# A change to a kernel

A Trainium2 kernel in Tile. Each change is traced through the code before it is run; then its result is given, and at the end why.

## The inputs

From the reference program:

~~~python
D_MODEL = 1024
BATCH = 1
SEQ = 256
DEPTH = 2
N_META = 16
RMS_EPS = 1e-6
CONV_WIDTH = 4
SSD_HEADS = 16
SSD_HEAD_DIM = 64
SSD_WIDTH = SSD_HEADS * SSD_HEAD_DIM
SSD_GROUPS = 2
SSD_HEADS_PER_GROUP = SSD_HEADS // SSD_GROUPS
SSD_STATE = 128
SSD_CHUNK = 128
SSD_CONV_DIM = SSD_WIDTH + 2 * SSD_GROUPS * SSD_STATE
LRU_WIDTH = D_MODEL
LRU_HEADS = 16
LRU_BLOCK = LRU_WIDTH // LRU_HEADS
LRU_C = 8.0
PROJ_COLS = SSD_WIDTH + SSD_CONV_DIM + SSD_HEADS + 2 * LRU_WIDTH
MIX_WIDTH = SSD_WIDTH + LRU_WIDTH
POOL_WINDOWS = (2, 4, 8, 16)
POOL_GROUPS = len(POOL_WINDOWS)
POOL_GROUP_DIM = D_MODEL // POOL_GROUPS
POOL_MAX_WINDOW = 16
MOE_GROUPS = 4
MOE_EXPERTS_PER_GROUP = 4
MOE_EXPERTS = MOE_GROUPS * MOE_EXPERTS_PER_GROUP
MOE_TOP_K = 2
D_EXPERT = D_MODEL // 2
N_EVEN = (DEPTH + 1) // 2
N_ODD = DEPTH // 2
kernel_name = "hybrid_ssd_rglru_pool_hmoe_meta"
~~~

The reference program's inputs, by name, type and shape:

~~~text
x: float32 [1, 256, 1024]
meta_tokens: float32 [16, 1024]
norm_final: float32 [1024]
mix_norm_even: float32 [1, 1024]
w_in: float32 [1, 1024, 4624]
ssd_conv_w: float32 [1, 4, 1536]
ssd_conv_b: float32 [1, 1536]
ssd_dt_bias: float32 [1, 16]
ssd_a_log: float32 [1, 16]
ssd_d: float32 [1, 16]
ssd_norm: float32 [1, 1024]
lru_conv_w: float32 [1, 4, 1024]
lru_conv_b: float32 [1, 1024]
lru_w_a: float32 [1, 16, 64, 64]
lru_b_a: float32 [1, 1024]
lru_w_x: float32 [1, 16, 64, 64]
lru_b_x: float32 [1, 1024]
lru_lambda: float32 [1, 1024]
w_out: float32 [1, 2048, 1024]
mix_norm_odd: float32 [1, 1024]
pool_w: float32 [1, 4, 256, 256]
pool_b: float32 [1, 1024]
pool_scale: float32 [1, 1024]
ffn_norm: float32 [2, 1024]
router_group_w: float32 [2, 1024, 4]
router_group_b: float32 [2, 4]
router_expert_w: float32 [2, 1024, 16]
router_expert_b: float32 [2, 16]
expert_w_gate: float32 [2, 16, 1024, 512]
expert_w_up: float32 [2, 16, 1024, 512]
expert_w_down: float32 [2, 16, 512, 1024]
~~~

## The kernel

This version passes the check below. Parts that the changes do not touch are left out, as marked.

~~~python
from contextlib import ExitStack
import concourse.bass as bass
import concourse.tile as tile
from concourse import mybir
from concourse._compat import with_exitstack
from concourse.masks import make_identity
F32 = mybir.dt.float32
F32R = mybir.dt.float32r
I32 = mybir.dt.int32
AF = mybir.ActivationFunctionType
ALU = mybir.AluOpType
AX = mybir.AxisListType
D = 1024
KD = 8
NMETA = 16
T = 272
TOK = [(0, 16), (16, 128), (144, 128)]
NH = 16
NG = 4
NJ = 4
NE = 16
DE = 512
CAP = 64
RES0 = 3
COLD = 6060
# ... lines 26 to 31 left out
RANK = -200
SLACK = 60
EPS = 1e-6
NHS = 17
HSW = KD * T
TINY = 1.1754943508222875e-38
MARKS = None
def fr(ap):
    return ap.bitcast(F32R)
def ff(ap):
    return ap.bitcast(F32)
class Op:
    __slots__ = ("i", "prio", "eng", "fn", "dur", "func", "preds", "succs", "left", "tiles", "est", "start", "end",
                 "phase", "bytes", "what", "sig", "port")
class Program:
    FUNC_SETS = {"Exp": "e", "Tanh": "esg", "Silu": "s", "Gelu_apprx_tanh": "g", "Sqrt": "q"}
    def __init__(self, nc):
        self.nc = nc
        self.ops = []
        self.access = {}
        self.bufs = {}
        self.first = {}
        self.direct = False
        self.rank = 0
        self.phase = "start"
        self.barriers = []
        self.filler = None
    def tile(self, pool, shape, dtype, tag, bufs, name=None):
        ap = pool.tile(shape, dtype, tag=tag, name=name or tag, bufs=bufs)
        self.bufs[ap.tensor.name] = (tag, bufs)
        return ap
    def engine(self, eng, key):
        prog = self
        class Proxy:
            engine = eng
            def __getattr__(self, method):
                call = getattr(eng, method)
                def record(*a, **k):
                    if prog.direct:
                        return call(*a, **k)
                    out = k["out"] if "out" in k else a[0]
                    writes = [out] + ([k["accum_out"]] if k.get("accum_out") is not None else [])
                    skip = 0 if "out" in k else 1
                    reads = [v for v in list(a[skip:]) + [v for n, v in k.items() if n not in ("out", "accum_out")]
# ... lines 76 to 84 left out
        return Proxy()
    def region(self, ap):
        dims = [tuple(d) for d in ap.ap]
        step = dims[0][0]
        p0, f0 = divmod(ap.offset, step)
        return p0, p0 + dims[0][1], f0, f0 + sum(s * (n - 1) for s, n in dims[1:]) + 1
    @staticmethod
    def cols(ap):
        n = 1
        for _, m in list(ap.ap)[1:]:
            n *= m
        return n
    def in_psum(self, ap):
        return self.bufs.get(ap.tensor.name, ("",))[0] in ("ps", "wm")
    def cost(self, key, method, out, reads, k):
        n = self.cols(out)
        ps_ = any(self.in_psum(r) for r in reads) or self.in_psum(out)
        m = max([n] + [self.cols(r) for r in reads])
        scal = sum(isinstance(k.get(w), bass.AP) for w in ("scale", "bias", "scalar", "scalar1"))
        scal += sum(self.cols(r) == 1 for r in reads if n > 1) if not scal else 0
        if method == "dma_start":
            dims = [tuple(d) for d in (reads[0] if out.tensor.name in self.bufs else out).ap]
            row = dims[-1][1] if dims[-1][0] == 1 else 1
            total = 1
            for _, q in dims:
                total *= q
            return max(total * 4, total // row * 160) / (405.0 if row >= 512 else 358.0)
        if key == "PE":
            passes, per = (1, 1 if n >= 256 else 4) if reads[0].dtype == F32R else (2, 2)
            if method == "transpose":
                passes, per = 1, 2
            share = {64: 2, 32: 4, 16: 4}.get(out.ap[0][1], 1)
            return passes * max(n * per / 2.4 / share, self.cols(reads[0]) / 1.2) + 2
        if key == "A":
            return (51 if ps_ else 94) + m / 1.2 + 93 * (scal + (k.get("accum_out") is not None))
        if method == "memset":
            return 35 + 0.84 * m if key == "G" else 7 + 1.04 * m
        if key == "V":
            if method == "reciprocal":
                return 69 + 6.25 * m
            if method in ("tensor_scalar", "tensor_copy"):
                return 66 + (1.04 if ps_ else 0.52) * m + 61 * scal
            return 68 + 1.042 * m + 61 * scal
        if method in ("affine_select", "iota"):
            return 170 + 0.57 * m
        return 176 + m * 3.33 if method in ("tensor_scalar", "tensor_copy") else 148 + 2.1 * m
    def port(self, key, method, out, reads):
        wide = [r for r in reads if self.cols(r) > 1 and not self.in_psum(r)]
        if key == "G":
            return method in ("tensor_tensor", "tensor_scalar")
        return key == "V" and (len(wide) > 1 or (method in ("tensor_scalar", "tensor_copy") and len(wide) == 1
                                                 and not self.in_psum(out)))
    def fill(self, fn):
        op = Op()
        op.i, op.eng, op.fn, op.phase = -1, None, fn, "fill"
        self.filler = op
    def add(self, key, fn, reads, writes, dur, func=None):
# ... lines 142 to 146 left out
        op.bytes = 0
        op.port = False
        op.sig = getattr(self, "sig", None)
        if MARKS is not None:
# ... lines 151 to 154 left out
            op.what = "%s:%d" % (f.f_code.co_name, f.f_lineno)
        for ap, w in [(r, False) for r in reads] + [(x, True) for x in writes]:
            name = ap.tensor.name
            if name not in self.bufs:
                continue
            psum = self.bufs[name][0] in ("ps", "wm")
            reg = (0, 128, 0, 1 << 30) if psum else self.region(ap)
            seen = self.access.setdefault(name, [])
            keep = []
# ... lines 164 to 172 left out
            if name not in op.tiles:
                op.tiles.append(name)
            self.first.setdefault(name, op.i)
        self.ops.append(op)
        return op
    def barrier(self, fn):
        op = Op()
        op.i, op.eng, op.fn, op.dur, op.func = len(self.ops), None, fn, 0, None
        op.prio, op.preds, op.succs, op.tiles, op.phase, op.bytes = op.i, set(), [], [], self.phase, 0
        self.ops.append(op)
        self.barriers.append(op)
    LAT = {"PE": 230, "A": 120, "V": 120, "G": 120, "SP": 1000}
    def order(self, spare=99, slack=SLACK):
        ops = self.ops
        uses = {}
        for op in ops:
# ... lines 189 to 192 left out
            for t in op.tiles:
                uses[t] = uses.get(t, 0) + 1
        ends = {t: 0 for t in uses}
        by_tag = {}
        for t in sorted(uses, key=lambda t: self.first[t]):
            by_tag.setdefault(self.bufs[t][0], []).append(t)
        free = {}
# ... lines 200 to 213 left out
        last = 0
# ... lines 215 to 219 left out
        def admit(op):
            if op.eng == "SP":
                return
            if op.i > limit:
                parked.append(op)
            else:
                ready[op.eng].append(op)
# ... lines 227 to 347 left out
    def issue(self):
        self.direct = True
        names = []
        for op in self.order():
            r = op.fn()
            if MARKS is not None and r is not None and hasattr(r, "ins"):
                MARKS.append((r.ins.name, op))
# ... lines 355 to 364 left out
):
    nc = tc.nc
    prog = Program(nc)
    V, A, G, PE, SP = (prog.engine(e, k) for e, k in (
        (nc.vector, "V"), (nc.scalar, "A"), (nc.gpsimd, "G"), (nc.tensor, "PE"), (nc.sync, "SP")))
    const = ctx.enter_context(tc.tile_pool(name="const", bufs=1))
    hsp = ctx.enter_context(tc.tile_pool(name="hsp", bufs=NHS))
    bp = ctx.enter_context(tc.tile_pool(name="bp", bufs=1))
    psp = ctx.enter_context(tc.tile_pool(name="psp", bufs=7, space=bass.MemoryType.PSUM))
    def ps(name):
        return prog.tile(psp, [128, 512], F32, "ps", 7, name)
    def one(name, shape, dt=F32):
        return prog.tile(const, shape, dt, name, 1, name)
    def b4(name):
        return prog.tile(bp, [128, 1024], F32, "b4", 7, name)
    def b2(name):
        return prog.tile(bp, [128, 512], F32, "b2", 4, name)
    def b1(name):
        return prog.tile(bp, [128, T], F32, "b1", 6, name)
    def mark(name):
        prog.phase = name
    def dump(name, ap):
        if dbg is not None and name in dbg:
            SP.dma_start(out=dbg[name], in_=ap)
    live = [0]
    def hs(name):
        assert live[0] < NHS, name
        live[0] += 1
        return prog.tile(hsp, [128, HSW], F32, "hs", NHS, name)
    def hs_free(n=1):
        live[0] -= n
    pieces = {}
    wq = []
    def cols_piece(src, c0, parts=1):
        def load():
            t = hs("w")
            v = t[:, : KD * 256].rearrange("p (k f) -> p k f", f=256)
            n = KD // parts
            for i in range(parts):
                SP.dma_start(
                    out=v[:, i * n:(i + 1) * n, :],
                    in_=src[i * n * 128:(i + 1) * n * 128, c0:c0 + 256].rearrange("(k p) f -> p k f", p=128),
                )
            return v
        return load
    ends = []
    def slab_end(t, n=1):
        w = t.shape[1]
        for j in range(n):
            e, k, c = len(ends) // 8, len(ends) // 4 % 2, len(ends) % 4
            dst = t[:, w - 128 * (j + 1):w - 128 * j]
            SP.dma_start(out=dst, in_=expert_w_up[0, e].rearrange("(p k) f -> p k f", k=KD)[
                :, 6 + k, c * 128:(c + 1) * 128])
            ends.append(dst)
        if len(ends) == 16:
            pieces[("u", 0, 0, 3)] = [[ends[8 * e_ + 4 * k_:8 * e_ + 4 * k_ + 4] for k_ in range(2)] for e_ in range(2)]
    def gu_piece(w, l, p, q):
        def load():
            t = hs("w")
            v = t[:, : 4 * 512].rearrange("p (e k f) -> p e k f", e=2, f=512)
            SP.dma_start(out=v, in_=w[l, 2 * p:2 * p + 2].rearrange("e (p k) f -> p e k f", k=KD)[
                :, :, 2 * q:2 * q + 2, :])
            if (l, p) == (0, 1) and len(ends) < 9:
                slab_end(t)
            return [v[:, 0], v[:, 1]]
        return load
    expert_w = dict(g=expert_w_gate, u=expert_w_up)
    def early_gu(l, kind):
        parts = []
        for e in range(2):
            v = b4("ew").rearrange("p (k f) -> p k f", f=512)
            SP.dma_start(out=v, in_=expert_w[kind][l, e].rearrange("(p k) f -> p k f", k=KD)[:, 6:8, :])
            parts.append(v)
        pieces[(kind, l, 0, 3)] = parts
    def dn_rows(p):
        return p < 7
    def dn_cols(l, p):
        c = [(256 * q, 256) for q in range(4)]
        return c[:3] + [(768, 128), (896, 128)] if (l, p) == (1, 7) else c
    def dn_row_piece(l, p, j):
        def load():
            t = hs("w")
            v = t[:, : 2 * D].rearrange("p (e f) -> p e f", e=2)
            SP.dma_start(out=v, in_=expert_w_down[l, 2 * p:2 * p + 2, (j // 2) * 256:(j // 2) * 256 + 256, :].rearrange(
                "e (p i) f -> p e i f", i=2)[:, :, j % 2, :])
            if (l, p) == (0, 0):
                slab_end(t)
            return v
        return load
    def dn_piece(l, p, c0, n):
        def load():
            t = hs("w")
            v = t[:, : 8 * n].rearrange("p (e j f) -> p e j f", e=2, f=n)
            SP.dma_start(out=v.rearrange("p e j f -> p (e j) f"),
                         in_=expert_w_down[l, 2 * p:2 * p + 2, :, c0:c0 + n].rearrange(
                             "e (j p) f -> p (e j) f", p=128))
            return v
        return load
    def gain_piece():
        t = hs("gfin")[:, 0:D]
        SP.dma_start(out=t, in_=norm_final.partition_broadcast(128))
        return t
    def pool_piece():
        t = hs("w")
        v = t[:, : 8 * 256].rearrange("p (k f) -> p k f", f=256)
        SP.dma_start(out=v, in_=pool_w[0].rearrange("g (k p) f -> p (g k) f", p=128))
        return v
# ... lines 472 to 492 left out
                    wq.append((("d", l, p, c[0]), dn_piece(l, p, *c)))
            if l == 0 and p == 6:
                wq.append((("pool",), pool_piece))
    wpos = [0]
    RES = [0]
    def pump(reserve=None, most=99):
        reserve = RES[0] if reserve is None else reserve
        while wpos[0] < len(wq) and live[0] < NHS - reserve and most > 0:
            most -= 1
            key, fn = wq[wpos[0]]
            pieces[key] = fn()
            wpos[0] += 1
    ident = one("ident", [128, 128], F32)
    identr = one("identr", [128, 128], F32R)
    ones = one("ones", [128, 128], F32)
    mle = one("mle", [128, 128], F32)
    mgt = one("mgt", [128, 128], F32)
    mgtr = one("mgtr", [16, 16], F32R)
    onesr = one("onesr", [128, 128], F32R)
    mltr = one("mltr", [128, 128], F32R)
    mlt0 = one("mlt0", [16, 128], F32R)
    quarters = one("quarters", [128, 16], F32)
    least = one("least", [128, 4, 4], F32)
    iota64 = one("iota64", [128, CAP], F32)
    first16 = one("first16", [128, 1], F32)
    prm_a = one("prm_a", [128, 108], F32)
    prm_b = one("prm_b", [128, 72], F32)
    gain_e = one("gain_e", [128, 2, KD], F32)
    dtb = one("dtb", [128, NH], F32)
    alog = one("alog", [128, NH], F32)
    dsk16 = one("dsk16", [128, NH], F32)
    dsk = one("dsk", [128, KD], F32)
    rw = one("rw", [128, 2, KD, 20], F32)
    rb = one("rb", [128, 2, 20], F32)
    hT = one("hT", [128, KD, T], F32)
    eps_t = one("eps_t", [128, 1], F32)
    def softplus(dst, v, n):
        t = b1("sp")
        av, y, s, s2, q = (t[:, i * n:i * n + n] for i in range(5))
        V.scalar_tensor_tensor(av, v, -1.0, v, op0=ALU.mult, op1=ALU.max)
        A.activation(y, av, AF.Exp, scale=-1.0)
        V.tensor_scalar(s, y, 2.0, None, op0=ALU.add)
        V.reciprocal(s, s)
        V.tensor_tensor(s, s, y, op=ALU.mult)
        V.tensor_tensor(s2, s, s, op=ALU.mult)
        V.tensor_scalar(q, s2, 1.0 / 15.0, None, op0=ALU.mult)
        for c in (13, 11, 9, 7, 5, 3):
            V.scalar_tensor_tensor(q, q, 1.0 / c, s2, op0=ALU.add, op1=ALU.mult)
        V.scalar_tensor_tensor(s, q, 1.0, s, op0=ALU.add, op1=ALU.mult)
        V.tensor_scalar(av, v, 0.0, None, op0=ALU.max)
        V.scalar_tensor_tensor(dst, s, 2.0, av, op0=ALU.mult, op1=ALU.add)
    def mixer0():
        SPLIT_IN = [(0, 4, A, V), (4, 2, A, V), (6, 2, A, G)]
        SPLIT_OUT = [(0, 4, A, V), (4, 2, A, V), (6, 2, A, G)]
        plans = {}
        NST = 26
        def split_bufs():
            return tuple(fr(b4(t)).rearrange("p (k f) -> p k f", k=4) for t in ("wh", "wl"))
        def split_part(step, parts, k0, n, eh, el):
            w = pieces[("s", step)][:, k0:k0 + n, :]
            wh, wl = (t[:, k0 % 4:k0 % 4 + n, :] for t in parts[k0 // 4])
            if eh is A:
                A.copy(wh, w)
            elif eh is not None:
                eh.tensor_scalar(wh, w, 1.0, None, op0=ALU.mult)
            if el is not None:
                return el.tensor_tensor(wl, w, ff(wh), op=ALU.subtract)
        def split_half(step, h):
            parts = plans.setdefault(step, [])
            parts.append(split_bufs())
            for k0, n, eh, el in SPLIT_IN if step < 18 else SPLIT_OUT:
                if k0 // 4 == h:
                    split_part(step, parts, k0, n, eh, el)
            if h:
                hs_free()
        def project_k(step, k, outs, xh, xl, cols=(0, 1)):
            wh, wl = plans[step][k // 4]
            for m in cols:
                ms_ = slice(m * 128, (m + 1) * 128)
                o = outs[m][:, :T]
                PE.matmul(o, wh[:, k % 4, ms_], xh[:, k, :], start=(k == 0), stop=False)
                PE.matmul(o, wh[:, k % 4, ms_], xl[:, k, :], start=False, stop=False)
                PE.matmul(o, wl[:, k % 4, ms_], xh[:, k, :], start=False, stop=(k == KD - 1))
            if k % 4 == 3 and step + 1 < NST and cols[0] == 0:
                split_half(step + 1, k // 4)
        def project(step, xh, xl):
            outs = [ps("pj"), ps("pj")]
            for cols in ((0,), (1,)) if step == NST - 1 else ((0, 1),):
                for k in range(KD):
                    project_k(step, k, outs, xh, xl, cols)
            return outs
# ... lines 584 to 590 left out
        SP.dma_start(out=pm, in_=mix_norm_even.rearrange("j (t p) -> (j t) p", p=128))
        prog.add("G", lambda: make_identity(nc, ident), [], [ident], 500)
        G.memset(ones, 1.0)
        jk = hs("jk")
# ... lines 595 to 597 left out
        pump(6, 1)
        wdt = b1("wdt")[:, :128].rearrange("p (k c) -> p k c", k=KD)
        pa = mts[:108, D:D + 128]
        pb = mts[:72, D + 128:D + 256]
        prm = []
        for dst, srcs in ((pa, (ssd_conv_w[0], ssd_conv_b, ssd_norm, lru_conv_w[0], lru_conv_b)), (None, ()),
# ... lines 604 to 610 left out
            for src in srcs:
                n = src.shape[0] * src.shape[1] // 128
                prm.append((dst[r:r + n, :], src.rearrange("j (t p) -> (j t) p", p=128)))
                r += n
        for l in range(2):
            prm.append((gain_e[:, l, :], ffn_norm[l].rearrange("(p k) -> p k", k=KD)))
            prm.append((rw[:, l, :, 0:4], router_group_w[l].rearrange("(k p) c -> p k c", p=128)))
            prm.append((rw[:, l, :, 4:20], router_expert_w[l].rearrange("(k p) c -> p k c", p=128)))
            prm.append((rb[:, l, 0:4], router_group_b[l].partition_broadcast(128)))
            prm.append((rb[:, l, 4:20], router_expert_b[l].partition_broadcast(128)))
        while prm:
            for _ in range(5):
                if prm:
                    dst, src = prm.pop(0)
                    SP.dma_start(out=dst, in_=src)
            pump(4, 1)
        mlt = b1("mlt")[:, :128]
        for t, cmp, sgn in ((mle, ALU.is_ge, 1), (mlt, ALU.is_gt, 1), (mgt, ALU.is_gt, -1)):
            G.affine_select(out=t, in_=ones, pattern=[[sgn, 128]], compare_op=cmp, fill=0.0, base=0,
                            channel_multiplier=-sgn)
        G.affine_select(out=least, in_=ones[:, 0:16].rearrange("p (a b) -> p a b", a=4),
                        pattern=[[1, 4], [-1, 4]], compare_op=ALU.is_gt, fill=0.0, base=0, channel_multiplier=0)
        G.tensor_tensor(quarters, ident[:, 0:16], ident[:, 32:48], op=ALU.add)
        for c in (64, 96):
            G.tensor_tensor(quarters, quarters, ident[:, c:c + 16], op=ALU.add)
        G.tensor_scalar(least, least, -TINY, None, op0=ALU.mult)
        G.affine_select(out=first16, in_=ones[:, 0:1], pattern=[[0, 1]], compare_op=ALU.is_gt, fill=0.0, base=16,
                        channel_multiplier=-1)
        G.tensor_scalar(identr, ident, 1.0, None, op0=ALU.mult)
        G.tensor_scalar(mgtr, mgt[:16, :16], 1.0, None, op0=ALU.mult)
        G.tensor_scalar(onesr, ones, 1.0, None, op0=ALU.mult)
        G.tensor_scalar(mltr, mlt, 1.0, None, op0=ALU.mult)
        G.memset(ff(mlt0), 0.0)
        for c in (0, 32):
            G.tensor_scalar(mlt0[:, c:c + 16], mlt[:16, 0:16], 1.0, None, op0=ALU.mult)
        G.iota(iota64, pattern=[[1, CAP]], base=1, channel_multiplier=0, allow_small_or_imprecise_dtypes=True)
        toks = [mt, xs[:, 0, :], xs[:, 1, :]]
        V.memset(eps_t, EPS)
        ss = one("ss", [128, 4], F32)
        rs = one("rs", [128, 3], F32)
        sq = one("sq0", [128, 3], F32)
        xh = one("xh0", [128, 3], F32)
        s0 = one("s0", [16, 2], F32)
        V.memset(ss, 1.0)
        A.activation(rs[:, 0:1], eps_t, AF.Sqrt)
        wb = prog.tile(psp, [128, 512], F32, "wm", 1, "wm")
        prog.fill(lambda: nc.tensor.transpose(wb[:, 0:128], ident, ident))
        A.activation(jk[:, 0:D], toks[1], AF.Square, accum_out=ss[:, 1:2])
        V.scalar_tensor_tensor(jk[:, D:D + 512], toks[2][:, 512:D], 1.0, toks[2][:, 512:D], op0=ALU.mult,
# ... lines 660 to 673 left out
        for i in (1, 2):
            for h in range(2):
                raw[i, h] = ps("raw")
                for j in range(4):
                    k = 4 * h + j
                    PE.transpose(raw[i, h][:, j * 128:(j + 1) * 128], toks[i][:, k * 128:(k + 1) * 128], ident)
        pmt = ps("pmt")
        for k in range(KD):
            PE.transpose(pmt[:, k * 16:k * 16 + 16], mt[:, k * 128:(k + 1) * 128], ident[:16, :16])
        mne = one("mne", [128, KD], F32)
        PE.transpose(pmt[:, 128:136], pm, ident[:8, :8])
        A.copy(mne, pmt[:, 128:136])
        def evac(e, i, h):
            dst = hT[:, 4 * h:4 * h + 4, 128 * i - 112:128 * i + 16]
            src = raw[i, h].rearrange("p (k t) -> p k t", k=4)
            return e.copy(dst, src) if e is A else e.tensor_copy(dst, src)
        evac(V, 1, 0)
        evac(A, 1, 1)
# ... lines 692 to 694 left out
        def normed(i, h, e):
            sl = slice(512 * h, 512 * h + 512)
            dst, src = (xm[:, sl], mt[:, sl]) if i == 0 else (xn[:, i - 1, sl], toks[i][:, sl])
            r = rs[:16, 0:1] if i == 0 else rs[:, i:i + 1]
            if e is A:
                A.activation(dst, src, AF.Copy, scale=r)
            else:
                V.tensor_scalar(dst, src, r, None, op0=ALU.mult)
# ... lines 703 to 713 left out
        def produce(k):
            b = ps("xn")
            kk = slice(k * 128, (k + 1) * 128)
            for i in (1, 2):
                PE.transpose(b[:, 128 * i - 112:128 * i + 16], xn[:, i - 1, kk], ident)
            PE.transpose(b[:, 0:16], xm[:, kk], ident[:16, :16])
            A.activation(Xh[:, k, :], b[:, :T], AF.Copy, scale=mne[:, k:k + 1])
            V.scalar_tensor_tensor(Xl[:, k, :], b[:, :T], mne[:, k:k + 1], ff(Xh[:, k, :]),
                                   op0=ALU.mult, op1=ALU.subtract)
        for k in range(KD + 2):
# ... lines 724 to 728 left out
            if k >= 2:
                project_k(0, k - 2, outs0, Xh, Xl)
        A.copy(hT[:, :, 0:16], pmt[:, 0:128].rearrange("p (k t) -> p k t", k=KD))
        hs_free()
        hs_free(3)
# ... lines 734 to 742 left out
        def conv_params():
            pt = ps("pt")
            PE.transpose(pt[:, :108], pa, ident[:108, :108])
            V.tensor_copy(prm_a, pt[:, :108])
        def params():
            pt = ps("pt")
            PE.transpose(pt[:, :72], pb, ident[:72, :72])
            V.tensor_copy(prm_b, pt[:, :72])
            V.tensor_copy(dsk[0:64, :], dsk16[0:64, 0::2])
# ... lines 752 to 760 left out
        def router_params():
            for l in range(2):
                V.tensor_tensor(rw[:, l], rw[:, l],
                                prm_b[:, 56 + 8 * l:64 + 8 * l, None].to_broadcast([128, KD, 20]), op=ALU.mult)
        st = {}
        def conv(pso, dst, w, b, t):
            A.activation(dst, pso[:, :T], AF.Identity, scale=w[:, 3, t:t + 1], bias=b[:, t:t + 1])
            for j in (1, 2, 3):
                V.scalar_tensor_tensor(dst[:, j:], pso[:, :T - j], w[:, 3 - j, t:t + 1], dst[:, j:],
                                       op0=ALU.mult, op1=ALU.add)
        silu_pend = []
        def flush_silu():
            while silu_pend:
                ap = silu_pend.pop(0)
                A.activation(ap, ap, AF.Silu)
        def post(step, outs):
            if step <= 5:
# ... lines 778 to 782 left out
            elif step <= 9:
                for m in range(2):
                    A.copy(st["z"][:, 2 * (step - 6) + m, :], outs[m][:, :T])
            elif step <= 13:
                for m in range(2):
                    t = 2 * (step - 10) + m
                    conv(outs[m], st["xb"][:, t, :], lcw, lcb, t)
            else:
                for m in range(2):
                    A.copy(st["gt"][:, 2 * (step - 14) + m, :], outs[m][:, :T])
        def act_tile(name):
            return hs(name).rearrange("p (k t) -> p k t", k=KD)
        def dt_proj():
            p = ps("dtp")
            for k2 in range(2):
                for a_ in (Xh, Xl):
                    for q in range(4):
                        k = 4 * k2 + q
                        PE.matmul(p[32 * q:32 * q + 16, :T], wdt[:, k, :], ff(a_[:, k, :]),
                                  start=(k2 == 0 and a_ is Xh), stop=(k2 == 1 and a_ is Xl))
            dtT = b1("dtT")
            G.memset(dtT, 0.0)
            for q in range(4):
                A.copy(dtT[32 * q:32 * q + 16], p[32 * q:32 * q + 16, :T])
            st["dtT"] = dtT
        dt, adt = one("dt", [128, 3, NH]), one("adt", [128, 3, NH])
        adh, adl = one("adh", [16, NH], F32R), one("adl", [16, NH], F32R)
        acs = one("acs", [128, 2, NH])
        def dt_chain():
            p = ps("dtt")
            dtr = one("dtr", [128, 3, NH])
            V.memset(dtr[:, 0, :], 0.0)
            for i, (o, sz) in enumerate(TOK):
                PE.matmul(p[:sz, i * 16:i * 16 + 16], st["dtT"][:, o:o + sz], quarters, start=True, stop=True)
                V.tensor_tensor(dtr[:sz, i, :], p[:sz, i * 16:i * 16 + 16], dtb[:sz], op=ALU.add)
            f = "p i h -> p (i h)"
            softplus(dt.rearrange(f), dtr.rearrange(f), 3 * NH)
            V.scalar_tensor_tensor(adt, dt, -1.0, aexp[:, None, :].to_broadcast([128, 3, NH]),
                                   op0=ALU.mult, op1=ALU.mult)
            V.tensor_copy(adh, adt[:16, 0, :])
            V.tensor_tensor(adl, adt[:16, 0, :], ff(adh), op=ALU.subtract)
            p = ps("acs")
            for c in (1, 2):
                PE.matmul(p[:, c * 16:c * 16 + 16], mle, adt[:, c, :], start=True, stop=True)
            V.tensor_copy(acs, p[:, 16:48].rearrange("p (c h) -> p c h", c=2))
            p = ps("acT")
            for c in (1, 2):
                PE.transpose(p[:16, (c - 1) * 128:c * 128], acs[:, c - 1, :], ident)
            ach, acl = (fr(b1(n)[:16, 0:256]) for n in ("ach", "acl"))
            st["ac"] = ach, acl
            A.copy(ach, p[:16, 0:256])
            V.tensor_tensor(acl, p[:16, 0:256], ff(ach), op=ALU.subtract)
        def tok_major_x(i):
            o, sz = TOK[i]
            dst = st["xdt"][i]
            for hf in range(2):
                p = ps("xtp")
                for t in range(4):
                    PE.transpose(p[:sz, t * 128:(t + 1) * 128], st["xT"][:, hf * 4 + t, o:o + sz], ident)
                V.tensor_tensor(
                    dst[:, hf * 512:(hf + 1) * 512].rearrange("p (h c) -> p h c", c=64),
                    p[:sz, :].rearrange("p (h c) -> p h c", c=64),
                    dt[:sz, i, hf * 8:hf * 8 + 8, None].to_broadcast([sz, 8, 64]), op=ALU.mult)
        def tok_major_b(i):
            o, sz = TOK[i]
            p = ps("btp")
            for g in range(2):
                PE.transpose(p[:sz, g * 128:(g + 1) * 128], st["BC"][:, g, o:o + sz], ident)
            A.copy(st["Bt"][:sz, i, :], p[:sz, 0:256])
        def decays():
            p = ps("dec")
            for i in range(2):
                sz = TOK[i][1]
                PE.matmul(p[:sz, i * 16:i * 16 + 16], mgt[:sz, :sz], adt[:sz, i, :], start=True, stop=True)
            PE.matmul(p[:, 32:48], ones, adt[:, 1, :], start=True, stop=True)
            dec = one("dec", [128, 3, NH])
            A.activation(dec[:16, 0, :], p[:16, 0:16], AF.Exp)
            A.activation(dec[:, 1:3, :].rearrange("p i h -> p (i h)"), p[:, 16:48], AF.Exp)
            st["dec"] = dec
        def xdd(i):
            sz = TOK[i][1]
            e = V if i == 0 else G
            e.tensor_tensor(
                st["xdd"][i].rearrange("p (h c) -> p h c", c=64),
                st["xdt"][i].rearrange("p (h c) -> p h c", c=64),
                st["dec"][:sz, i, :, None].to_broadcast([sz, 16, 64]), op=ALU.mult)
        def states():
            S1, S2 = st["S"]
            for g in range(2):
                p = ps("st0")
                PE.matmul(p, st["Bt"][:16, 0, g * 128:(g + 1) * 128], st["xdd"][0][:, g * 512:(g + 1) * 512],
                          start=True, stop=True)
                A.copy(S1[:, g * 512:(g + 1) * 512], p)
            for g in range(2):
                p = ps("st1")
# ... lines 878 to 905 left out
        def chunk0():
            r0h, r0l = (fr(b1(n)[:16, 0:256]).rearrange("p (h l) -> p h l", h=NH) for n in ("r0h", "r0l"))
            for dst, src in ((r0h, adh), (r0l, adl)):
                G.tensor_tensor(dst, mle[:16, None, :16].to_broadcast([16, NH, 16]),
                                ff(src)[:, :, None].to_broadcast([16, NH, 16]), op=ALU.mult)
            p = ps("sg0")
            f = "p h l -> p (h l)"
            PE.matmul(p[:16, :256], mgtr, r0h.rearrange(f), start=True, stop=False)
            PE.matmul(p[:16, :256], mgtr, r0l.rearrange(f), start=False, stop=True)
            m0 = b1("m0")[:16, 0:256].rearrange("p (h l) -> p h l", h=NH)
# ... lines 916 to 984 left out
        def split_act(src_hi_lo, val, k):
            hi, lo = src_hi_lo
            A.copy(hi[:, k, :], val)
            V.tensor_tensor(lo[:, k, :], val, ff(hi[:, k, :]), op=ALU.subtract)
        def group_root():
            st["rg"] = [b1("rg") for _ in range(2)]
            for g in range(2):
                A.activation(st["rg"][g], st["gs"][g][:, :T], AF.Sqrt, scale=1.0 / 512.0, bias=eps_t)
        def group_norm():
            for g in range(2):
                rg = st["rg"][g]
                V.reciprocal(rg, rg)
                for t in range(4):
                    k = 4 * g + t
                    v = st["xT"][:, k, :]
                    V.scalar_tensor_tensor(v, v, gnorm[:, k:k + 1], rg, op0=ALU.mult, op1=ALU.mult)
                    split_act(st["ys"], v, k)
        def lru_gates(t):
            xb = st["xb"][:, t, :]
            pr, pi = ps("lr"), ps("li")
            PE.matmul(pr[:, :T], st["lw"][:, 0, t, :], xb, start=True, stop=True)
            PE.matmul(pi[:, :T], st["lw"][:, 1, t, :], xb, start=True, stop=True)
            thr = st["la"][:, t, :]
            thi = b1("thi")
            A.activation(thr, pr[:, :T], AF.Tanh, scale=0.5, bias=hba[:, 0, t:t + 1])
            A.activation(thi, pi[:, :T], AF.Tanh, scale=0.5, bias=hba[:, 1, t:t + 1])
            A.activation(st["lq"][:, t, :], thr, AF.Tanh, scale=sp2[:, t:t + 1], bias=sp2[:, t:t + 1])
            A.activation(thr, thr, AF.Exp, scale=sp4n[:, t:t + 1], bias=sp4n[:, t:t + 1])
            V.scalar_tensor_tensor(xb, thi, 1.0, xb, op0=ALU.add, op1=ALU.mult)
        def lru_sqrt(t0, t1):
            A.activation(st["lq"][:, t0:t1, :], st["lq"][:, t0:t1, :], AF.Sqrt, scale=0.25)
        def lru_scan(t):
            a, q, w = st["la"][:, t, :], st["lq"][:, t, :], st["xb"][:, t, :]
            V.scalar_tensor_tensor(q, a, 1.0, q, op0=ALU.add, op1=ALU.mult)
            V.tensor_tensor(q, q, w, op=ALU.mult)
            V.tensor_scalar(q[:, 0:1], w[:, 0:1], 0.5, None, op0=ALU.mult)
            V.tensor_tensor_scan(w, a, q, 0.0, op0=ALU.mult, op1=ALU.add)
        def lru_out(t):
            w, gt = st["xb"][:, t, :], st["gt"][:, t, :]
            V.tensor_tensor(w, w, gt, op=ALU.mult)
            split_act(st["yl"], w, t)
        def load_lw():
            lw = hs("lw")[:, : 2 * KD * 128].rearrange("p (w t j) -> p w t j", w=2, t=KD)
            st["lw"] = lw
            G.memset(lw, 0.0)
            for wi, src in enumerate((lru_w_a, lru_w_x)):
                for hf in range(2):
                    A.dma_start(
                        out=lw[64 * hf:64 * hf + 64, wi, :, 64 * hf:64 * hf + 64],
                        in_=src[0].rearrange("(t a) i j -> a i t j", a=2)[hf])
        side = {}
        def at(step, fn, *a):
            side.setdefault(step, []).append((fn, a))
        def alloc_hl(key):
            st[key] = [fr(hs(key)).rearrange("p (k t) -> p k t", k=KD) for _ in range(2)]
        def alloc_x():
            xd = hs("xdt")
            st["xdt"] = [st["BCt"][:16, 4 * T:4 * T + D], xd[:, 0:D], xd[:, D:2 * D]]
            xe = hs("xdd")
            st["xdd"] = [xe[:16, D:2 * D], xe[:, 0:D]]
            st["Bt"] = b2("Bt").rearrange("p (i n) -> p i n", i=2)
        def alloc_s():
            s = hs("S")
            st["S"] = [s[:, 0:D], s[:, D:2 * D]]
# ... lines 1049 to 1099 left out
        def gelu():
            A.activation(st["gt"], st["gt"], AF.Gelu_apprx_tanh)
# ... lines 1102 to 1106 left out
        for step in range(NST):
# ... lines 1108 to 1129 left out
            flush_silu()
            for fn, a in side.get(step, ()):
                fn(*a)
            if step < 18:
                post(step, outs)
            else:
                for m in range(2):
                    k = 2 * ((step - 18) % 4) + m
                    V.tensor_tensor(hT[:, k, :], outs[m][:, :T], hT[:, k, :], op=ALU.add)
                if step in (21, 25):
                    hs_free(2)
                if step >= 22:
                    rows(0, step - 22, step == 22, step == 25)
            if step == 17:
                hs_free(2)
    ms = {}
    def rows(l, kp, first, last):
        tl = TOK if l == 0 else TOK[1:]
        nt = len(tl)
        order = (1, 2, 0) if l == 0 else (0, 1)
        if first:
            ms["hn"] = [fr(hs("hnt") if sz == 128 else b4("hn0")) for _, sz in tl]
            if l == 0:
                G.memset(ff(ms["hn"][0]), 0.0)
            ms["pl"] = ps("pl")
            ms["ss"] = one("mss", [128, nt, 4])
            V.memset(ms["ss"], 0.0)
            A.activation(one("sqrt%d" % l, [128, 1]), hT[:, 2 * kp, 16:17], AF.Sqrt, scale=0.0, bias=eps_t)
            if l == 0:
                ms["hm"] = b2("hm")[:, : KD * 48].rearrange("p (k t) -> p k t", k=KD)
                G.memset(ms["hm"], 0.0)
        pl = ms["pl"]
        by = {}
        for k in (2 * kp, 2 * kp + 1):
            by[k] = [hT[:, k, o:o + sz] for o, sz in tl]
            if l == 0:
                V.tensor_copy(ms["hm"][:, k, :].rearrange("p (a t) -> p a t", t=16)[:, 0::2, :],
                              hT[:, k, None, 0:16].to_broadcast([128, 2, 16]))
                by[k][0] = ms["hm"][:, k, :]
            for i in order:
                PE.matmul(pl[:by[k][i].shape[1], i * 20:i * 20 + 20], by[k][i], rw[:, l, k, :],
                          start=(first and k % 2 == 0 and i == order[0]),
                          stop=False)
            if not last:
                continue
            sq = b1("sq")[:, :256]
            A.activation(sq, hT[:, k, 16:], AF.Square)
            if l == 0:
                sq0 = b1("sq0")[:, :48]
                A.activation(sq0, by[k][0], AF.Square)
                PE.matmul(pl[:48, 60:61], sq0, ones[:, 0:1], start=False, stop=False)
            for i in range(nt - 2, nt):
                o = tl[i][0] - 16
                PE.matmul(pl[:, 60 + i:61 + i], sq[:, o:o + 128], ones[:, 0:1], start=False,
                          stop=(k % 2 == 1 and i == nt - 1))
        for i, (o, sz) in enumerate(tl):
            b = ps("tk")
            n = 48 if sz == 16 else sz
            for j in range(2):
                PE.transpose(b[:n, j * 128:(j + 1) * 128], by[2 * kp + j][i], ident)
            src = b[:, 0:256].rearrange("p (q k) -> p q k", k=KD)
            hi, lo = (ms["hn"][i][:, s * D:(s + 1) * D].rearrange("p (k q) -> p q k", k=KD)[:, 32 * kp:32 * kp + 32, :]
                      for s in ((0, 0) if sz == 16 else (0, 1)))
            r0 = 32 if sz == 16 else 0
            if not last:
                A.activation(b[:n, 256:512], b[:n, 0:256], AF.Square, accum_out=ms["ss"][:n, i, kp:kp + 1])
            A.copy(hi[:n], src[:n])
            V.tensor_tensor(lo[r0:n], src[r0:n], ff(hi[r0:n]), op=ALU.subtract)
    def prelude(l):
        tl = TOK if l == 0 else TOK[1:]
        nt = len(tl)
        def sm(name, shape, dt=F32):
            return one(name, [128] + shape, dt)
        pl = ms["pl"]
        rs, sq, xh = sm("mrs", [nt]), sm("msq", [nt]), sm("mxh", [nt])
        lg = sm("lg", [nt, 20])
        if l == 0:
# ... lines 1207 to 1209 left out
        for n, i, j in ((128, 1, 3), (48, 0, 1)) if l == 0 else ():
            V.tensor_tensor(var[:n, i:j], pl[:n, 60 + i:60 + j], var[:n, i:j], op=ALU.add)
        A.activation(sq, var, AF.Sqrt, scale=1.0 / D, bias=eps_t)
        V.tensor_scalar(xh, var, -0.5 / D, -0.5 * EPS, op0=ALU.mult, op1=ALU.add)
# ... lines 1214 to 1216 left out
        V.scalar_tensor_tensor(rs, sq, 1.5, rs, op0=ALU.add, op1=ALU.mult)
        for i, (_, sz) in enumerate(tl):
            n = 48 if sz == 16 else sz
            V.scalar_tensor_tensor(lg[:n, i, :], pl[:n, i * 20:i * 20 + 20], rs[:n, i:i + 1], rb[:n, l, :],
                                   op0=ALU.mult, op1=ALU.add)
        lq = lg.rearrange("p i (g j) -> p (i g) j", j=4)
# ... lines 1223 to 1241 left out
        if l == 0:
            PE.matmul(pr[:, 0:16], mlt0, selr[:16, 0, :], start=True, stop=False)
            PE.matmul(pr[:, 16:48], onesr[:16], selr[:16, 0, None, :].to_broadcast([16, 2, NE]), start=False, stop=False)
        PE.matmul(pr[:, (nt - 2) * 16:nt * 16], mltr, selr[:, nt - 2:].rearrange(f), start=(l == 1), stop=False)
        PE.matmul(pr[:, nt * 16 - 16:nt * 16], onesr, selr[:, nt - 2, :], start=False, stop=True)
        rm = sm("rm", [nt, NE])
        V.scalar_tensor_tensor(rm, pr[:, : nt * 16].rearrange("p (i e) -> p i e", i=nt), 1.0, sel,
                               op0=ALU.add, op1=ALU.mult)
        ms.update(rm=rm, rs=rs)
# ... lines 1251 to 1293 left out
    def moe(l):
        mark(f"moe{l}")
        tl = TOK if l == 0 else TOK[1:]
        nt = len(tl)
        NT = T if l == 0 else 256
# ... lines 1299 to 1305 left out
        def build_S(Q):
            S = fr(b4("S")[:, : nt * 256]).rearrange("p (i s) -> p i s", i=nt)
            for i in range(nt):
                V.tensor_tensor(S[:, i, :].rearrange("p (e r) -> p e r", e=4),
                                rm[:, i, 4 * Q:4 * Q + 4, None].to_broadcast([128, 4, CAP]),
                                iota64[:, None, :].to_broadcast([128, 4, CAP]), op=ALU.is_equal)
            S_t[Q] = S
        def gather_cols(S, n, k0=0, k1=KD):
            for k in range(k0, k1):
                p = ps("xgp")
                parts = [(i, s) for i, (_, sz) in enumerate(tl) for s in range(1 if sz == 16 else 2)]
                for c, (i, s) in enumerate(parts):
                    PE.matmul(p[:, :n], hn[i][:, s * D + k * 128:s * D + (k + 1) * 128], S[:, i, :n],
                              start=(c == 0), stop=(c == len(parts) - 1))
                A.activation(xgh[k // 4][:, k % 4, :n], p[:, :n], AF.Copy, scale=gain_e[:, l, k:k + 1])
        def gather(Q):
            gather_cols(S_t[Q], 256)
# ... lines 1323 to 1340 left out
        def gate_up(p, gs, gb, ub):
            if p:
                for q in range(4):
                    gu_quarter("g", gb, p, q)
            sg = b2("sg")
            A.activation(sg, gb, AF.Silu, scale=gs[:, 1:2])
            if p:
                ub = ps("ub")
                for q in range(4):
                    gu_quarter("u", ub, p, q)
            V.scalar_tensor_tensor(sg, ub, gs[:, 1:2], sg, op0=ALU.mult, op1=ALU.mult)
            return sg
        def ptrans(S, g3):
# ... lines 1354 to 1363 left out
            gs = prog.tile(bp, [128, 2], F32, "gs", 3, "gs")
# ... lines 1365 to 1370 left out
            return Pt, gs
        def hidden_t(sg, by_row=False):
            tp = ps("htp")
            for j in range(4):
                src = sg[:, (j // 2) * 256:(j // 2) * 256 + 256].rearrange("p (q i) -> p i q", i=2)[:, j % 2, :]
                PE.transpose(tp[:, j * 128:(j + 1) * 128], src if by_row else sg[:, j * 128:(j + 1) * 128], ident)
            ht = b2("ht").rearrange("p (j s) -> p j s", j=4)
            A.copy(ht.rearrange("p j s -> p (j s)"), tp)
            return ht
        def scale_y(y, yb, gs, c0, n):
            yh, yl = (t[:, c0:c0 + n] for t in y)
            A.activation(yh, yb, AF.Copy, scale=gs[:, 0:1])
            V.scalar_tensor_tensor(yl, yb, gs[:, 0:1], ff(yh), op0=ALU.mult, op1=ALU.subtract)
# ... lines 1384 to 1542 left out
        G.affine_select(out=own2, in_=own2, pattern=[[0, 4], [1, 128]], compare_op=ALU.is_ge, fill=0.0, base=0,
                        channel_multiplier=-1)
        G.affine_select(out=bm[:, :, 0:16], in_=bm[:, :, 0:16], pattern=[[32, 4], [0, 16]], compare_op=ALU.is_ge,
                        fill=0.0, base=NMETA - 1, channel_multiplier=-1)
# ... lines 1547 to 1598 left out
        A.activation(own2, own2, AF.Copy, scale=rs[:, 2:3])
# ... lines 1600 to 1612 left out
        ms["pl"] = pl = ps("pl")
# ... lines 1614 to 1666 left out
    HELD = [4, 4, 4, 4, 4, 4, 7, 7, 9, 10, 11, 13, 12, 8, 11, 10, 8, 8, 6, 6, 6, 4, 4, 4, 4, 4]
    ROOM = [min(NHS - HELD[j] + j - i for j in range(i, 26)) for i in range(26)]
# ... lines 1669 to 1688 left out
_INS = ['x', 'meta_tokens', 'norm_final', 'mix_norm_even', 'w_in', 'ssd_conv_w', 'ssd_conv_b', 'ssd_dt_bias',
# ... lines 1690 to 1692 left out
_OUTS = [((1, 256, 1024), 'float32')]
def kernel(**inputs):
# ... lines 1695 to 1701 left out
    for name in _INS:
        a = _np.ascontiguousarray(inputs[name])
        arrays[f"in_{name}_dram"] = a
        args.append(nc.dram_tensor(f"in_{name}_dram", a.shape, _mybir.dt.from_np(a.dtype), kind="ExternalInput").ap())
    for i, (shape, dtype) in enumerate(_OUTS):
        dt = _mybir.dt.from_np(_np.dtype(dtype))
        args.append(nc.dram_tensor(f"out_{i}_dram", shape, dt, kind="ExternalOutput").ap())
# ... lines 1709 to 1713 left out
~~~

## The check

Each version is built for the chip and then run in the instruction-level simulator with its race detector on. The run must end, and the outputs must be finite and agree with the reference within bounds. A version can fail by a data race, a semaphore race, a deadlock, NaN or inf, wrong values, a read of memory that it has not written, or a refusal by the build. The simulator fills memory that was never written with NaN and refuses most reads of bytes that still belong to an earlier tile. Tile gives a tile its slot at its first write; tiles of one tag take their slots in the order in which the code first writes them, while other ready work may be reordered; a deadlock over slots is found when the kernel is built. The race detector takes semaphore waits and drains, with what follows from them, as order. Queue order serves between TensorE's matmuls and transposes, except in the row-tile case below; on another engine it does not order a compute instruction's write after an earlier compute instruction's read, whatever the distance. It also counts as data races, when nothing orders them, two engines on one PSUM bank and 32-partition quadrant, reads included; two matmuls from different row tiles of one tiling mode into one bank and quadrant; and two Pool instructions in which different Q7 cores both read or both write the same 16 partitions, the cores being counted from each operand's start partition. A wait on an engine's compute instruction covers its earlier compute instructions. Most reads of SBUF or PSUM bytes last written under another tensor's name are refused, padding included.

## Change 1, to the kernel above

~~~diff
--- before.py
+++ after.py
@@ -113,7 +113,7 @@
             passes, per = (1, 1 if n >= 256 else 4) if reads[0].dtype == F32R else (2, 2)
             if method == "transpose":
                 passes, per = 1, 2
-            share = {64: 2, 32: 4, 16: 4}.get(out.ap[0][1], 1)
+            share = {64: 2, 32: 4, 20: 4, 16: 4}.get(out.ap[0][1], 1)
             return passes * max(n * per / 2.4 / share, self.cols(reads[0]) / 1.2) + 2
         if key == "A":
             return (51 if ps_ else 94) + m / 1.2 + 93 * (scal + (k.get("accum_out") is not None))
@@ -511,7 +511,7 @@
     onesr = one("onesr", [128, 128], F32R)
     mltr = one("mltr", [128, 128], F32R)
     mlt0 = one("mlt0", [16, 128], F32R)
-    quarters = one("quarters", [128, 16], F32)
+    quarters = one("quarters", [128, 20], F32)
     least = one("least", [128, 4, 4], F32)
     iota64 = one("iota64", [128, CAP], F32)
     first16 = one("first16", [128, 1], F32)
@@ -630,9 +630,9 @@
                             channel_multiplier=-sgn)
         G.affine_select(out=least, in_=ones[:, 0:16].rearrange("p (a b) -> p a b", a=4),
                         pattern=[[1, 4], [-1, 4]], compare_op=ALU.is_gt, fill=0.0, base=0, channel_multiplier=0)
-        G.tensor_tensor(quarters, ident[:, 0:16], ident[:, 32:48], op=ALU.add)
+        G.tensor_tensor(quarters, ident[:, 0:20], ident[:, 32:52], op=ALU.add)
         for c in (64, 96):
-            G.tensor_tensor(quarters, quarters, ident[:, c:c + 16], op=ALU.add)
+            G.tensor_tensor(quarters, quarters, ident[:, c:c + 20], op=ALU.add)
         G.tensor_scalar(least, least, -TINY, None, op0=ALU.mult)
         G.affine_select(out=first16, in_=ones[:, 0:1], pattern=[[0, 1]], compare_op=ALU.is_gt, fill=0.0, base=16,
                         channel_multiplier=-1)
@@ -813,7 +813,7 @@
             dtr = one("dtr", [128, 3, NH])
             V.memset(dtr[:, 0, :], 0.0)
             for i, (o, sz) in enumerate(TOK):
-                PE.matmul(p[:sz, i * 16:i * 16 + 16], st["dtT"][:, o:o + sz], quarters, start=True, stop=True)
+                PE.matmul(p[:sz, i * 16:i * 16 + 16], st["dtT"][:, o:o + sz], quarters[:, 0:16], start=True, stop=True)
                 V.tensor_tensor(dtr[:sz, i, :], p[:sz, i * 16:i * 16 + 16], dtb[:sz], op=ALU.add)
             f = "p i h -> p (i h)"
             softplus(dt.rearrange(f), dtr.rearrange(f), 3 * NH)
@@ -1154,11 +1154,19 @@
             ms["pl"] = ps("pl")
             ms["ss"] = one("mss", [128, nt, 4])
             V.memset(ms["ss"], 0.0)
+            ms["lgT"] = b1("lgT")
+            G.memset(ms["lgT"], 0.0)
             A.activation(one("sqrt%d" % l, [128, 1]), hT[:, 2 * kp, 16:17], AF.Sqrt, scale=0.0, bias=eps_t)
             if l == 0:
                 ms["hm"] = b2("hm")[:, : KD * 48].rearrange("p (k t) -> p k t", k=KD)
                 G.memset(ms["hm"], 0.0)
         pl = ms["pl"]
+        if last:
+            for i in order:
+                o, sz = tl[i]
+                for r0 in (0, 32) if sz == 16 else (0,):
+                    PE.matmul(pl[r0:r0 + sz, i * 20:i * 20 + 20], ms["lgT"][:, o:o + sz], quarters,
+                              start=(i == order[0]), stop=False)
         by = {}
         for k in (2 * kp, 2 * kp + 1):
             by[k] = [hT[:, k, o:o + sz] for o, sz in tl]
@@ -1166,12 +1174,10 @@
                 V.tensor_copy(ms["hm"][:, k, :].rearrange("p (a t) -> p a t", t=16)[:, 0::2, :],
                               hT[:, k, None, 0:16].to_broadcast([128, 2, 16]))
                 by[k][0] = ms["hm"][:, k, :]
-            for i in order:
-                PE.matmul(pl[:by[k][i].shape[1], i * 20:i * 20 + 20], by[k][i], rw[:, l, k, :],
-                          start=(first and k % 2 == 0 and i == order[0]),
-                          stop=False)
             if not last:
                 continue
+            for i in order:
+                PE.matmul(pl[:by[k][i].shape[1], i * 20:i * 20 + 20], by[k][i], rw[:, l, k, :], start=False, stop=False)
             sq = b1("sq")[:, :256]
             A.activation(sq, hT[:, k, 16:], AF.Square)
             if l == 0:
@@ -1182,6 +1188,13 @@
                 o = tl[i][0] - 16
                 PE.matmul(pl[:, 60 + i:61 + i], sq[:, o:o + 128], ones[:, 0:1], start=False,
                           stop=(k % 2 == 1 and i == nt - 1))
+        if kp == 2:
+            lp = ps("lp")
+            for k in range(6):
+                q = 32 * (k % 4)
+                PE.matmul(lp[q:q + 20, :T], rw[:, l, k, :], hT[:, k, :], start=(k < 4), stop=(k > 1))
+            for q in range(4):
+                A.copy(ms["lgT"][32 * q:32 * q + 20], lp[32 * q:32 * q + 20, :T])
         for i, (o, sz) in enumerate(tl):
             b = ps("tk")
             n = 48 if sz == 16 else sz
~~~

### Trace

1. The hunks, in order.
- `cost`: `share` gains the key 20; a timing estimate, which `order` can use in choosing the order that `issue` emits.
- `quarters` grows from [128, 16] to [128, 20] fp32, 16 bytes more per partition.
- The three GpSimd adds that build `quarters` read 20 columns of `ident` at 0, 32, 64, 96.
- `dt_chain` reads `quarters[:, 0:16]`.
- `rows`, under `first`: a new tile `lgT`, tag "b1" (6 slots, [128, 272]), zeroed by `G.memset`.
- `rows`, under `last`: fold matmuls of `lgT` with `quarters` into `pl`, with `start=(i == order[0])`.
- The router matmuls into `pl` move behind `if not last: continue`, all `start=False`.
- `rows`, `kp == 2`: a new PSUM tile `lp` (tag "ps"), six matmuls into four quadrants, four ScalarE copies into `lgT`.

2. `quarters`. Column c is 1 on partitions c, 32+c, 64+c, 96+c, for c in 0..19. The widest read is `ident[:, 96:116]`, inside 128 columns. Columns 0..15 are the old values, so `dt_chain` gets the same operand as before.

3. Calls of `rows`. Layer 0: `rows(0, step - 22, step == 22, step == 25)`, so kp = 0..3, `first` at 0, `last` at 3. The k values 0..5 go through `lp` at kp = 2 and k = 6, 7 go directly at kp = 3. Are `hT[:, 0:6]` final at kp = 2? Steps 22, 23, 24 add k = (0,1), (2,3), (4,5) before `rows` is called. They are. The printed lines show no layer-1 call of `rows`.

4. The `lp` matmuls by hand:
- k=0: q=0, start.
- k=1: q=32, start.
- k=2: q=64, start, stop.
- k=3: q=96, start, stop.
- k=4: q=0, stop.
- k=5: q=32, stop.

The Trainium skill, page "PSUM — Partial Sum Buffer", states that a first matmul clears bits only over its bank and the quadrants it writes, and that groups in different quadrants are independent. Quadrant 0 holds k0+k4, quadrant 1 k1+k5, quadrant 2 k2, quadrant 3 k3. The operands are fp32 SBUF, contraction 128, 272 columns within the 512 of a bank, output starts at 0/32/64/96. All use rows from partition 0, so these are column tiles of one row tile. `rw` already carries the gain from `router_params`.

5. Copies into `lgT`. Each reads `lp[32q:32q+20, :272]`, exactly the partitions written in step 4. Partitions 20..31 of each quadrant keep the memset zeros, so the 128-partition contraction of the fold reads nothing unwritten. Memset, copies and matmul reads are on one tile under one name, and Tile tracks them. The fold yields, per token and logit c, the sum of rows c, 32+c, 64+c, 96+c: the k = 0..5 partial logits.

6. The fold into `pl`, layer 0, order (1, 2, 0):
- i=1: `pl[0:128, 20:40]`, start, clears all four quadrants of the bank.
- i=2: `pl[0:128, 40:60]`, bits clear, overwrites.
- i=0, r0=0: `pl[0:16, 0:20]`, overwrites; r0=32: `pl[32:48, 0:20]`, overwrites.

Only one matmul has `start`, since order[0] = 1 has sz = 128 and a single r0. These are TensorE instructions in queue order on one row tile.

7. Is `pl[16:32, 0:20]` written? The fold for i=0 writes partitions 0..15 and 32..47 only. The same page records that on trn2 any matmul write sets the bit for the whole 32-partition quadrant in its columns, leaving the data of unaddressed partitions untouched, and that a later matmul without the first flag adds onto that stale data. So after `pl[0:16, 0:20]`, partitions 16..31 of columns 0..19 have the bit set and no data from this tile.

8. The next write there. At k=6, i=0, `by[k][0] = ms["hm"][:, k, :]` has 48 columns, so `PE.matmul(pl[:48, 0:20], ..., start=False)` covers partitions 0..47. On 16..31 it adds 0 (the zero gap of `hm`) onto whatever the slot holds. Before the change the first write of these columns was this 48-partition matmul with clear bits, which overwrote 16..31 with zeros. That write is gone: nothing in the printed lines initialises `pl[16:32, 0:20]`, and `pl` is first written at the fold.

9. What the slot holds. The "ps" slots have carried many earlier tiles, among them the `pj` outputs over all 128 partitions and 272 columns, so the bytes belong to an earlier tile. The accumulate consumes them. `prelude` then reads them with `n = 48`: `V.scalar_tensor_tensor(lg[:n, i, :], pl[:n, i * 20:i * 20 + 20], ...)`. If the simulator treats the accumulate as a read of the destination, it refuses bytes of an earlier tile at k=6. If it does not, rows 16..31 of `lg[:, 0, :]` become stale values in place of the bias alone. How the simulator classes the accumulate, the Trainium skill does not say.

10. Where the stale rows would go. The ranks use `selr[:16, 0, :]`, but `rm = (pr + 1) * sel` and `build_S` use all 128 rows of tile 0. `hn[0]` rows 16..31 are transposes of zero columns. `first16` exists as a mask, and its use lies in lines left out (prelude, gates). A finite stale value could therefore be harmless; a NaN would not be.

11. Other columns of `pl`. Column 60: first write `pl[:48, 60:61]` at k=6 with clear bits, an overwrite, then k=7 adds; `prelude` reads 48 rows. Columns 61, 62 are full-height. For layer 1, `rows` would take `order = (0, 1)`, both sz = 128, and the fold would read `lgT[:, 16:144]` and `[:, 144:272]`, full height with no gap. Line `ms["pl"] = pl = ps("pl")` in the omitted layer-1 code suggests a separate path there; its lines are left out.

12. Slots. `lgT` holds one of six "b1" slots from kp=0 until the fold at kp=3, which precedes `sq` and `sq0`. Whether side work uses "b1" in steps 22..25 is decided in lines left out. `pl` now takes its "ps" slot later, at kp=3, while `lp` lives briefly at kp=2: `pl` was held across these steps before, so the peak among two `pj`, three `tk` and one more stays at most 6 of 7. `lp` is released by its four copies, which need no further slot.

13. Weighing. Steps 2 to 6 and 11 to 12 close on the printed lines. The fault is the gap `pl[16:32, 0:20]`: bits set per quadrant by the 16-partition fold, data never written under `pl`, then accumulated onto and read, on every schedule, in layer 0. The forecast is a refused read of bytes still held by an earlier tile; NaN is second, and a pass remains possible if the simulator keeps bits per element or lets finite stale rows through to be masked.

Verdict before the run: it reads memory that it has not written, or goes out of bounds (chance of passing: 30 in 100).

### Result

The version read memory that it had not written, or went out of bounds.

~~~text
RuntimeError: Attempt to read data for psum tensor pl_409 (id: 117) accessed memory that's potentially conflicting with
  - pj_429 (line 60, id: 127)
~~~

## Trying a fix

Steps 7 and 8 found this: rows 16..31 of `pl_409` (id 117) still belong to `pj_429` (id 127, line 60) when an add reads them. The 48-row matmul of k=6 must write that region first; the fold can then add, and needs no padded operand.

~~~diff
--- before.py
+++ after.py
@@ -1162,10 +1162,4 @@
                 G.memset(ms["hm"], 0.0)
         pl = ms["pl"]
-        if last:
-            for i in order:
-                o, sz = tl[i]
-                for r0 in (0, 32) if sz == 16 else (0,):
-                    PE.matmul(pl[r0:r0 + sz, i * 20:i * 20 + 20], ms["lgT"][:, o:o + sz], quarters,
-                              start=(i == order[0]), stop=False)
         by = {}
         for k in (2 * kp, 2 * kp + 1):
@@ -1178,5 +1172,12 @@
                 continue
             for i in order:
-                PE.matmul(pl[:by[k][i].shape[1], i * 20:i * 20 + 20], by[k][i], rw[:, l, k, :], start=False, stop=False)
+                PE.matmul(pl[:by[k][i].shape[1], i * 20:i * 20 + 20], by[k][i], rw[:, l, k, :],
+                          start=(k == 2 * kp and i == order[0]), stop=False)
+            if k == 2 * kp:
+                for i in order:
+                    o, sz = tl[i]
+                    for r0 in (0, 32) if sz == 16 else (0,):
+                        PE.matmul(pl[r0:r0 + sz, i * 20:i * 20 + 20], ms["lgT"][:, o:o + sz], quarters,
+                                  start=False, stop=False)
             sq = b1("sq")[:, :256]
             A.activation(sq, hT[:, k, 16:], AF.Square)
~~~

At k=6 the i=1 matmul clears all four quadrants, and the 48-row matmul then overwrites rows 0..47 of columns 0..19, zeros in the gap included. The fold adds only to written rows, and k=7 adds after it. The fold still precedes `sq`, so the order of first writes in "b1" and "ps" stays. Remaining risks are rounding that changes a router choice, slots, and layer 1, whose code lies largely in left-out lines. Chance of passing: 80 in 100.

The patched version passed the check.

The run confirms that the 48-row matmul at k=6 may be the first to write the gap and that the fold may add after it; the patched version was not run on a chip. The patch cures the fault and gives up no part of the change: k = 0..5 still go through `lp`. "must write that region first" is too strong, since a fold operand of 48 columns with a zero gap would also write those rows.

## Why change 1 failed

The deciding rule is in the Trainium skill, page "PSUM — Partial Sum Buffer": on trn2 a matmul sets the written-bit for its whole 32-partition quadrant in its columns, so a later matmul without the first flag adds onto stale data. Before the change, a 48-partition matmul on clear bits came first there. By that page a chip would also keep stale sums; whether they reach the output depends on lines left out.

The trace in hindsight. Steps 7 and 8 decided it, and they hold. Step 9 named `pj` as a previous holder, which the message confirms.

Step 12 claims too much in "`pl` was held across these steps before, so the peak ... stays at most 6 of 7": the count takes two `pj` from `project` and the `tk`, `lp` and `pl` tiles of `rows`, and the lines that place side work in steps are left out, so the bound is not established. Step 10 and the layer-1 remark of step 11 also rested on left-out lines. Step 13 is therefore false where it says that steps "11 to 12 close on the printed lines".

The result settles that the stale bytes are refused, not let through and masked. It also answers the question of step 9, by inference: the simulator counts an accumulate on a set bit as a read of its destination, since otherwise the k=6 write would have put the gap under `pl` before `prelude` read it. Slots built without deadlock, and the patched version, which keeps the order of first writes, passed.

To carry over. When the first matmul into a PSUM region is replaced by narrower ones, list the partitions and columns that each writes against the widest later accumulate or read. On trn2 a matmul that writes part of a quadrant sets the bits of all 32 partitions in its columns, so a later wider matmul without the first flag adds onto the gap in those columns and does not overwrite it. Two cures are to let the widest matmul write first and to make the narrow ones as wide.
